# Paired-head score schedule in latent attention: the low-order rope pass now also covers the context logits, and the context steps move

A Trainium2 kernel in Tile, reviewed for correctness before it was run.

## The reference

~~~python
import math
import jax, jax.numpy as jnp
from jax import lax
import numpy as np
D_MODEL = 1024
BATCH = 1
SEQ = 128
DEPTH = 1
DEC_BATCH = 1
DEC_SEQ = 1024
PAST_LEN = 256
GRID_W = 64
EPS = 1e-6
A_HEADS = 4
A_HEAD_DIM = 128
A_WIDTH = A_HEADS * A_HEAD_DIM
CHUNK = 128
MLA_HEADS = 4
QK_NOPE = 128
QK_ROPE = 64
V_HEAD = 128
B_WIDTH = MLA_HEADS * V_HEAD
Q_RANK = 256
KV_RANK = 128
AXIS_PAIRS = QK_ROPE // 4
ROPE_THETA = 10000.0
Q_BLOCK = 128
ATTN_SCALE = 1.0 / math.sqrt(QK_NOPE + QK_ROPE)
IN_WIDTHS = (A_WIDTH, A_WIDTH, A_WIDTH, Q_RANK, KV_RANK, QK_ROPE, B_WIDTH)
IN_WIDTH = 3 * A_WIDTH + Q_RANK + KV_RANK + QK_ROPE + B_WIDTH
MIX_WIDTH = A_WIDTH + B_WIDTH
kernel_name = 'hymba_chunkmlp_mla_diffusion_step'
def _rmsnorm(x, g):
    xf = x.astype(jnp.float32)
    y = xf * lax.rsqrt(jnp.mean(xf * xf, axis=-1, keepdims=True) + EPS)
    return (y * g.astype(jnp.float32)).astype(x.dtype)
def _split_in(z):
    idx = [int(i) for i in np.cumsum(IN_WIDTHS)[:-1]]
    return jnp.split(z, idx, axis=-1)
def _grid_rope(n_tokens, dtype):
    rows = n_tokens // GRID_W
    r, cc = jnp.meshgrid(jnp.arange(rows), jnp.arange(GRID_W), indexing='ij')
    r = r.reshape(-1).astype(jnp.float32)
    cc = cc.reshape(-1).astype(jnp.float32)
    inv = ROPE_THETA ** (-jnp.arange(AXIS_PAIRS, dtype=jnp.float32) / AXIS_PAIRS)
    ang = jnp.concatenate([r[:, None] * inv, cc[:, None] * inv], axis=-1)
    return jnp.cos(ang).astype(dtype), jnp.sin(ang).astype(dtype)
def _rope(x, cos, sin):
    half = QK_ROPE // 2
    x1, x2 = x[..., :half], x[..., half:]
    return jnp.concatenate([x1 * cos - x2 * sin, x1 * sin + x2 * cos], axis=-1)
def _chunk_mlp(u, v, w_s, b_s, g_v):
    B, L, _ = u.shape
    n = L // CHUNK
    u = jax.nn.gelu(u)
    v = _rmsnorm(jax.nn.gelu(v).reshape(B, L, A_HEADS, A_HEAD_DIM), g_v)
    v = v.reshape(B, n, CHUNK, A_HEADS, A_HEAD_DIM)
    mixed = jnp.einsum('hpq,bnqhd->bnphd', w_s, v) + b_s.T[:, :, None]
    return u * mixed.reshape(B, L, A_WIDTH)
def _expand_kv(ckv, w_ukv):
    B, L, _ = ckv.shape
    kv = (ckv @ w_ukv).reshape(B, L, MLA_HEADS, QK_NOPE + V_HEAD)
    return kv[..., :QK_NOPE], kv[..., QK_NOPE:]
def _block_attention(q_nope, q_ropes, key_sets):
    B, Lq, H, _ = q_nope.shape
    nb = Lq // Q_BLOCK
    v_all = jnp.concatenate([ks[2] for ks in key_sets], axis=1)
    def one_block(i):
        s0 = i * Q_BLOCK
        qn = lax.dynamic_slice_in_dim(q_nope, s0, Q_BLOCK, axis=1)
        logits = []
        for qr, (kn, kr, _) in zip(q_ropes, key_sets):
            qrb = lax.dynamic_slice_in_dim(qr, s0, Q_BLOCK, axis=1)
            logits.append(jnp.einsum('bqhn,bkhn->bhqk', qn, kn)
                          + jnp.einsum('bqhr,bkr->bhqk', qrb, kr))
        s = jnp.concatenate(logits, axis=-1).astype(jnp.float32) * ATTN_SCALE
        p = jax.nn.softmax(s, axis=-1).astype(v_all.dtype)
        return jnp.einsum('bhqk,bkhv->bqhv', p, v_all)
    out = lax.map(one_block, jnp.arange(nb))
    return jnp.moveaxis(out, 0, 1).reshape(B, Lq, H * V_HEAD)
def _front(x, cond, norm_g, w_ada, b_ada, w_in, w_s, b_s, g_v, q_norm_g, w_uq, kv_norm_g):
    B, L, _ = x.shape
    mod = jax.nn.silu(cond) @ w_ada + b_ada
    shift, scale, gate = jnp.split(mod[:, None, :], 3, axis=-1)
    h = _rmsnorm(x, norm_g) * (1 + scale) + shift
    u, v, g_a, c_q, c_kv, k_rope, g_b = _split_in(h @ w_in)
    a_out = _chunk_mlp(u, v, w_s, b_s, g_v) * jax.nn.silu(g_a)
    q = (_rmsnorm(c_q, q_norm_g) @ w_uq).reshape(B, L, MLA_HEADS, QK_NOPE + QK_ROPE)
    ckv = _rmsnorm(c_kv, kv_norm_g)
    return gate, a_out, g_b, q[..., :QK_NOPE], q[..., QK_NOPE:], ckv, k_rope
def _back(x, gate, a_out, attn, g_b, w_o):
    y = jnp.concatenate([a_out, attn * jax.nn.silu(g_b)], axis=-1) @ w_o
    return x + gate * y
def setup_inputs(seed: int = 0) -> dict:
    key = jax.random.key(seed)
    ks = jax.random.split(key, 20)
    def nrm(k, shape, scale=1.0):
        return jax.random.normal(k, shape, jnp.float32) * scale
    return {
        'x_prompt': nrm(ks[0], (BATCH, SEQ, D_MODEL)),
        'x_sample': nrm(ks[1], (DEC_BATCH, DEC_SEQ, D_MODEL)),
        'cache_ckv': nrm(ks[2], (DEC_BATCH, DEPTH, PAST_LEN, KV_RANK)),
        'cache_krope': nrm(ks[3], (DEC_BATCH, DEPTH, PAST_LEN, QK_ROPE)),
        'c': nrm(ks[4], (DEC_BATCH, D_MODEL)),
        'c_ctx': nrm(ks[5], (D_MODEL,)),
        'norm_g': 1.0 + nrm(ks[6], (DEPTH, D_MODEL), 0.02),
        'w_ada': nrm(ks[7], (DEPTH, D_MODEL, 3 * D_MODEL), D_MODEL ** -0.5),
        'b_ada': nrm(ks[8], (DEPTH, 3 * D_MODEL), 0.01),
        'w_in': nrm(ks[9], (DEPTH, D_MODEL, IN_WIDTH), D_MODEL ** -0.5),
        'w_s': nrm(ks[10], (DEPTH, A_HEADS, CHUNK, CHUNK), CHUNK ** -0.5),
        'b_s': nrm(ks[11], (DEPTH, A_HEADS, CHUNK), 0.02),
        'g_v': 1.0 + nrm(ks[12], (DEPTH, A_HEADS, A_HEAD_DIM), 0.02),
        'q_norm_g': 1.0 + nrm(ks[13], (DEPTH, Q_RANK), 0.02),
        'w_uq': nrm(ks[14], (DEPTH, Q_RANK, MLA_HEADS * (QK_NOPE + QK_ROPE)), Q_RANK ** -0.5),
        'kv_norm_g': 1.0 + nrm(ks[15], (DEPTH, KV_RANK), 0.02),
        'w_ukv': nrm(ks[16], (DEPTH, KV_RANK, MLA_HEADS * (QK_NOPE + V_HEAD)), KV_RANK ** -0.5),
        'w_o': nrm(ks[17], (DEPTH, MIX_WIDTH, D_MODEL), MIX_WIDTH ** -0.5),
        'final_g': 1.0 + nrm(ks[18], (D_MODEL,), 0.02),
    }
def reference(x_prompt, x_sample, cache_ckv, cache_krope, c, c_ctx, norm_g, w_ada, b_ada,
              w_in, w_s, b_s, g_v, q_norm_g, w_uq, kv_norm_g, w_ukv, w_o, final_g):
    xp, xs = x_prompt, x_sample
    cos, sin = _grid_rope(x_sample.shape[1], x_sample.dtype)
    new_ckv, new_kr = [], []
    for l in range(DEPTH):
        p = (norm_g[l], w_ada[l], b_ada[l], w_in[l], w_s[l], b_s[l], g_v[l],
             q_norm_g[l], w_uq[l], kv_norm_g[l])
        gate, a_out, g_b, qn, qr, ckv, kr = _front(xp, c_ctx[None, :], *p)
        kn, vv = _expand_kv(ckv, w_ukv[l])
        attn = _block_attention(qn, (qr,), ((kn, kr, vv),))
        xp = _back(xp, gate, a_out, attn, g_b, w_o[l])
        new_ckv.append(ckv)
        new_kr.append(kr)
        gate, a_out, g_b, qn, qr, ckv, kr = _front(xs, c, *p)
        kn, vv = _expand_kv(ckv, w_ukv[l])
        ckv_c = cache_ckv[:, l]
        kn_c, v_c = _expand_kv(ckv_c, w_ukv[l])
        kr_c = cache_krope[:, l]
        qr_rot = _rope(qr, cos[:, None, :], sin[:, None, :])
        kr_rot = _rope(kr, cos, sin)
        attn = _block_attention(qn, (qr_rot, qr), ((kn, kr_rot, vv), (kn_c, kr_c, v_c)))
        xs = _back(xs, gate, a_out, attn, g_b, w_o[l])
    y_prompt = _rmsnorm(xp, final_g)
    y_sample = _rmsnorm(xs, final_g)
    return (y_prompt, y_sample, jnp.stack(new_ckv, axis=1), jnp.stack(new_kr, axis=1))
_drawn_inputs = setup_inputs
def setup_inputs(seed=0):
    import zlib
    import numpy as np
    out = dict(_drawn_inputs(seed))
    spreads = {}
    factors = {'cache_ckv': 7.759,
     'cache_krope': 8.0,
     'norm_g': 3.154,
     'b_ada': 5.478,
     'b_s': 65.832,
     'g_v': 73.047,
     'q_norm_g': 23.493,
     'kv_norm_g': 22.283,
     'final_g': 23.186}
    for name, (base, spread) in spreads.items():
        noise = np.random.default_rng([zlib.crc32(name.encode()), seed]).standard_normal(out[name].shape)
        drawn = base * np.exp(spread * noise) if base else spread * noise
        out[name] = __import__('jax').numpy.asarray(drawn.astype(out[name].dtype))
    for name, factor in factors.items():
        out[name] = (out[name] * factor).astype(out[name].dtype)
    return out
~~~

## The kernel before

This version passed the check below.

Parts that the change does not touch are left out, as marked.

~~~python
import math
from contextlib import ExitStack
import concourse.bass as bass
import concourse.tile as tile
from concourse import mybir
from concourse.masks import make_identity
from concourse._compat import with_exitstack
F32 = mybir.dt.float32
F32R = mybir.dt.float32r
BF16 = mybir.dt.bfloat16
I32 = mybir.dt.int32
AF = mybir.ActivationFunctionType
ALU = mybir.AluOpType
AX = mybir.AxisListType
PSUM = bass.MemoryType.PSUM
P = 128
NT = 9
NS = 8
NK = 8
GW = 3 * P
SWITCH = 4
HEADS0 = 5
DL = 3.8
PRE = 2
VLAST = 16
EARLY = 4
EPS = 1e-6
ATTN_SCALE = 1.0 / math.sqrt(192.0)
CTX0 = 9 * P
V67P = 4.0
NLAG = 4
W1 = 8
LOWT = 0.65
PAIRS0 = 7
LARGE = tuple(f"w{k}" for k in range(8))
ORDER12, ORDER3, RAWS = (0, 1, 2), (1, 2, 0), 3
W2 = 0
RH = 4
FT = 2
CUT = 640
LASTP = ((0, 512), (512, 768), (768, 1024))
R2 = 3
FB = 0
W3 = 0
MIXP = 3.0
class Plan:
    def __init__(self):
        self.steps, self.made, self.free, self.resources = [], {}, {}, {}
    def add(self, key, eng, cost, fn, deps=(), prio=5.0, takes=(), gives=(), lag=0.1):
        self.steps.append((prio, len(self.steps), key, eng, cost, fn, tuple(deps), takes, gives, lag))
    def run(self):
        left = sorted(self.steps, key=lambda s: s[:2])
        back = []
        now = 0.0
        self.shares = {"V": 0.0, "G": 0.0}
        while left:
            for b in [b for b in back if b[0] <= now]:
                back.remove(b)
                self.resources[b[1]] += 1
            moved = False
            for s in left:
                _, _, key, engs, cost, fn, deps, takes, gives, lag = s
                when = [(max(self.free[e.upper()], now) + (cost[n] if len(engs) > 1 else cost), n) for n, e in enumerate(engs)]
                eng = engs[min(when)[1]]
                if self.free[eng.upper()] > now + 1e-6 or any(self.made.get(d, 1e9) > now + 1e-6 for d in deps):
                    continue
                if any(self.resources[r] < takes.count(r) for r in takes):
                    continue
                for r in takes:
# ... lines 70 to 98 left out
            if not moved:
                later = [t for t in (*self.free.values(), *self.made.values(), *(b[0] for b in back)) if t > now + 1e-6]
                assert later, [(s[2], [d for d in s[6] if d not in self.made], s[7]) for s in left]
                now = min(later)
    log = []
def f32(ap):
    return ap.bitcast(F32)
@with_exitstack
def tile_hymba_step(ctx: ExitStack, tc: tile.TileContext, I, O):
    nc = tc.nc
    V, S, G, T = nc.vector, nc.scalar, nc.gpsimd, nc.tensor
    def opened(name, bufs=1, space=None, side=None):
# ... lines 111 to 115 left out
        cm = tc.tile_pool(**kw)
# ... lines 117 to 123 left out
    def rsqrt_ops(pool, v, n, tag):
        r = pool.tile([P, n], F32, tag=f"{tag}r", name=f"{tag}r")
        t = pool.tile([P, n], F32, tag=f"{tag}t", name=f"{tag}t")
        w = pool.tile([P, n], F32, tag=f"{tag}w", name=f"{tag}w")
# ... lines 128 to 145 left out
    def rsqrt_paced(pool, ssq, n, width, tag, then):
        v = pool.tile([P, n], F32, tag=f"{tag}v", name=f"{tag}v")
        r, ops = rsqrt_ops(pool, v, n, tag)
        later(0.0, lambda: V.tensor_scalar(v, ssq, 1.0 / width, EPS, op0=ALU.mult, op1=ALU.add))
        for i, op in enumerate(ops):
            later(0.2 * (i + 1), op)
        later(0.2 * (len(ops) + 1), lambda: then(r))
    def mean_eps(pool, ssq, n, width, tag):
        v = pool.tile([P, n], F32, tag=f"{tag}v", name=f"{tag}v")
        V.tensor_scalar(v, ssq, 1.0 / width, EPS, op0=ALU.mult, op1=ALU.add)
        return v
    def passes3(ps, terms):
        n = len(terms)
        for j, (wh, wl, xh, xl) in enumerate(terms):
            T.matmul(ps, wh, xh, start=j == 0, stop=False)
            T.matmul(ps, wh, xl, start=False, stop=False)
            T.matmul(ps, wl, xh, start=False, stop=j == n - 1)
    now = [0.0]
    waiting = []
    def later(dt, fn):
        waiting.append((now[0] + dt, fn))
        waiting.sort(key=lambda w: w[0])
# ... lines 168 to 218 left out
    ident = pc.tile([P, P], F32, tag="ident", name="ident")
    make_identity(nc, ident)
    ones = pc.tile([P, P], F32, tag="ones", name="ones")
    V.memset(ones, 1.0)
    onesr = pc.tile([P, 1], F32R, tag="onesr", name="onesr")
    V.tensor_copy(onesr, ones[:, 0:1])
    cst = pc.tile([P, 64], F32, tag="cst", name="cst")
# ... lines 226 to 231 left out
    at = pc.tile([P, 8, 2, 2], F32, tag="at", name="at")
    gbias = pc.tile([P, 8], F32, tag="gbias", name="gbias")
    V.scalar_tensor_tensor(gbias, badaT[:, :, 1], 1.0, normg, op0=ALU.add, op1=ALU.mult)
    c_gd, gd = opened("gd", space=bass.MemoryType.DRAM)
    gdram = gd.tile([4, 512], F32, tag="gdram", name="gdram")
    scl = pc.tile([P, NT], F32, tag="scl", name="scl")
    nscl = pc.tile([P, NT], F32, tag="nscl", name="nscl")
    mixA = mx.tile([P, 4, NT * P], F32, tag="mixA", name="mixA")
# ... lines 240 to 243 left out
    csp = va.tile([P, 8, 32], F32, tag="csp", name="csp")
# ... lines 245 to 247 left out
    sel = va.tile([P, 2], F32, tag="sel", name="sel")
    V.tensor_reduce(sel, ident.rearrange("p (j c) -> p c j", j=4)[:, 0:2, :], axis=AX.X, op=ALU.add)
    def slot(i, name, shape, dt=F32):
        return (va if i in ("D0", "D1") else vb).tile([P] + shape, dt, tag=i, name=name)
    areas = {(x, y): ht.tile([P, 4, 2, 512], F32R, tag=f"area{x}{y}", name=f"area{x}{y}") for x in range(2) for y in range(2)}
    areap = ht.tile([P, 8, 2, P], F32R, tag="areap", name="areap")
# ... lines 254 to 266 left out
    def load_wv(k):
        wvr[k] = w1.tile([P, 512], F32, tag=f"wr{k % 3}", name=f"wvr{k}")
# ... lines 269 to 280 left out
    def split_w1(k, raw, n, pre):
        both = w1.tile([P, 2, n], F32R, tag=f"w{k}", name=f"{pre}{k}")
        h_, l_ = both[:, 0, :], both[:, 1, :]
        pool_copy(h_, raw)
        G.tensor_tensor(l_, raw, f32(h_), op=ALU.subtract)
        return h_, l_
    def matvec(acc, chunk, cond, k0=0):
        for i, rows in enumerate(chunk):
            kk = k0 + i
            sc = cs[:, cond, kk : kk + 1]
# ... lines 291 to 294 left out
    def load_ada(k):
        out = []
        both = slot(f"D{k % 3}", f"ada{k}", [8, 256])
        for hf_ in range(2):
            nc.sync.dma_start(both[:, 4 * hf_ : 4 * hf_ + 4, :], I["ada_ss"][k][:, hf_ * 4 : hf_ * 4 + 4, :])
        return [both[:, i, :] for i in range(8)]
    mps, rowsb = {}, {}
    def mod_rows(k):
        mps[k] = psa.tile([P, 512], F32, tag="acc", name=f"mod{k}")
# ... lines 304 to 307 left out
    def mod_copy(k, e=None):
        rowsb[k] = vb.tile([P, 256], F32, tag="acc", name=f"rows{k}", bufs=2)
# ... lines 310 to 319 left out
    def transposes(k, ts_, ps):
        for j, t in enumerate(ts_):
            T.transpose(ps[:, j * P : (j + 1) * P], x_block(t, k), ident)
    turns = [0]
    def modulate(k, c0, c1, ps, cond, hf=None, low=None):
        w = c1 - c0
        if hf is None:
            hf = w1.tile([P, 512], F32, tag=f"hf{turns[0] % 3}", name=f"hf{k}{c0}")
# ... lines 328 to 330 left out
        S.activation(hf[:, :w], ps, AF.Identity, bias=at[:, k, cond, 0:1], scale=at[:, k, cond, 1:2])
        if low is None:
            lo_of(lo, hf[:, :w], hi)
        else:
            low.append(lambda: lo_of(lo, hf[:, :w], hi))
    def v_terms(k, t, acc):
        a, b = h_of(k, t)
# ... lines 338 to 345 left out
    kvg = mc.tile([P, P], F32, tag="kvg", name="kvg")
    vacc = {}
    xps = {}
    def square(eng, t, out):
        junk = vb.tile([P, 1024], BF16, tag="junk" if eng is S else "junkV", name=f"junk{t}")
# ... lines 351 to 363 left out
    def first_stats(ts_, engs):
        ssq = vb.tile([P, 3], F32, tag="ssq", name=f"ssq{ts_[0]}", bufs=2)
        for j, t in enumerate(ts_):
            square(engs[j], t, ssq[:, j : j + 1])
        return rsqrt(vb, mean_eps(vb, ssq, 3, 1024.0, "x3"), 3, "x3")
    def h_pe(k, n):
        ts_ = ((0, 1, 2, 3), (4, 5), (0, 1, 2), (3, 4, 5))[n]
        xps[k, n] = pst.tile([P, 512], F32, tag="t", name=f"xT{k}{n}")
# ... lines 372 to 379 left out
    with tc.manual_schedule(engines=engines):
        warm = psa.tile([P, 512], F32, tag="acc", name="warm")
# ... lines 382 to 397 left out
        for t in range(5):
            vacc[t] = psa.tile([P, 512], F32, tag="acc", name=f"vacc{t}")
        r0 = first_stats([0, 1, 2], (S, V, S))
        for j, eng in enumerate((S, V, V)):
            scale_x(eng, j, r0[:, j : j + 1])
        wvh[0], wvl[0] = split_w1(0, wvr[0], 512, "v")
# ... lines 404 to 408 left out
        ssq1 = vb.tile([P, 3], F32, tag="ssq", name="ssq3", bufs=2)
# ... lines 410 to 437 left out
        for k in range(2, NK):
# ... lines 439 to 461 left out
            if k == 5:
                ssq2 = vb.tile([P, 3], F32, tag="ssq", name="ssq6", bufs=2)
                for j, eng in enumerate((S, V, V)):
                    square(eng, 6 + j, ssq2[:, j : j + 1])
            if k == 6:
# ... lines 467 to 473 left out
    mixB = mb.tile([P, 4, NT * P], F32, tag="mixB", name="mixB")
    c_zr, zr = opened("zr", side="right")
    zraw = zr.tile([P, NT, 448], F32, tag="zraw", name="zraw")
    ssz = zr.tile([P, NT, 2], F32, tag="ssz", name="ssz")
    wsT = vc.tile([P, 4, P], F32, tag="wsT", name="wsT")
    bsb = vc.tile([P, 4, P], F32, tag="bsb", name="bsb")
# ... lines 480 to 485 left out
    MP = 3, 3, 3, 3
    MQ = 1.2, 1.2, 0.5, 0.5
    VG, COST = "vG", (0.72, 1.25)
    VG2, COST2, HIGH2 = "v", 1.25, (1.05, 1.3)
    LOWL = 0.4
    SG, HIGH = "SG", (0.62, 0.75)
# ... lines 492 to 495 left out
    def place_for(key, name, shape, dt=F32):
        held[key] = larges.pop(0) if math.prod(shape) > 512 else places.pop(0)
        return w1.tile([P] + shape, dt, tag=held[key], name=name)
# ... lines 499 to 503 left out
    def bank(pool, tag, name):
        return pool.tile([P, 512], F32, tag=tag, name=name)
    def rsqrt_steps(key, pool, ssq, n, width, tag, prio, deps):
        cell = {}
        def begin():
            v = pool.tile([P, n], F32, tag=f"{tag}v", name=f"{tag}v")
# ... lines 510 to 518 left out
    def post_steps(ts_):
        n, t0 = len(ts_), ts_[0]
        def gelu(t):
            if t == t0:
                ssv[t0] = vc.tile([P, 3, 4], F32, tag="ssv", name=f"ssv{t}", bufs=2)
            gv[t] = vc.tile([P, 4, P], F32, tag="gv", name=f"gv{t}", bufs=3)
            S.activation(gv[t], vacc[t].rearrange("p (h d) -> p h d", h=4), AF.Gelu_apprx_tanh)
        def squares(t, j):
            junk = vc.tile([P, 512], BF16, tag="junk", name=f"junkv{t}")
# ... lines 528 to 551 left out
    def h_steps(k, prio):
        low, cell = [], {}
        def pe():
            hps[k] = bank(pst, "t", f"h2{k}")
            transposes(k, (6, 7, 8), hps[k])
        def part(c0, c1, cond):
            hf = place_for(("hf", k, cond), f"hf2{k}{cond}", [512])
            modulate(k, c0, c1, hps[k][:, c0 - 6 * P : c1 - 6 * P], cond, hf, low)
# ... lines 560 to 577 left out
    def wq_steps(k):
# ... lines 579 to 581 left out
        def high():
# ... lines 583 to 589 left out
            pool_copy(wqh[k], wq_raw[k][:, :448])
        def low():
            lo_of(wql[k], wq_raw[k][:, :448], wqh[k])
            leave(("wqr", k))
# ... lines 594 to 603 left out
    def z_steps(t, prio):
# ... lines 605 to 612 left out
        def squares():
            j1 = sm.tile([P, 256], BF16, tag="j1", name=f"j1{t}", bufs=1)
# ... lines 615 to 625 left out
    def gate_steps(j):
        cell = {}
        def load(i):
            cell[i] = vc.tile([P, 4, 256], F32, tag="ada", name=f"adag{j}{i}")
# ... lines 630 to 635 left out
        def bias():
            cell["r"] = vc.tile([2, 256], F32, tag="grow", name=f"grow{j}")
# ... lines 638 to 649 left out
    NJ = 6
    HALF = (slice(0, 512), slice(512, 1024))
    A11, A12, A21, A22 = areas[0, 0], areas[0, 1], areas[1, 0], areas[1, 1]
    MOVING = {1: A11, 2: A12, 5: A21, 6: A11, 3: A12, 7: A21, 4: A22}
    SEQ = [(ph, q) for q in ORDER12 for ph in (1, 2)] + [(ph, q) for q in (0, 1, 2) for ph in (5, 6)]
    SEQ += [(ph, q) for q in ORDER3 for ph in ("b", 3)] + [(ph, q) for q in (0, 1, 2) for ph in (7, 4)]
    NEEDS = {1: ((0, 0),), 2: ((1, 0),), 5: ((0, 0), (0, 1)), 6: ((1, 1),), "b": ((0, 1),), 3: ((1, 1),), 7: ((1, 1), (0, 1)), 4: ("t", (1, 0))}
# ... lines 657 to 660 left out
    t2d = gd.tile([3, P, 1024], F32, tag="t2d", name="t2d")
# ... lines 662 to 674 left out
    def weight_steps(ph, q, prio):
# ... lines 676 to 709 left out
        def high(e):
            wop[ph, q] = [place_for((i, ph, q), f"wop{i}{ph}{q}", [2, 4, P], F32R) for i in range(2)]
            rounded(e, wop[ph, q][0], src())
        def low():
            lo_of(wop[ph, q][1], src(), wop[ph, q][0])
            leave(*gone)
# ... lines 716 to 721 left out
    CHAIN = {1: 1, 2: 1, 5: 5, 6: 6, 7: 7, 4: 7, 3: 3}
    FIRST = (1, 5, 6, 7, 3)
# ... lines 724 to 751 left out
    def own_tile(j, name):
        return pools["b0" if j < 2 else "b1"].tile([P, 512], F32, tag=f"{name}{j}", name=f"{name}{j}")
# ... lines 754 to 802 left out
    def sum_steps():
        for g in range(2):
# ... lines 805 to 811 left out
            def made(d, tag):
                d[g] = pools["b2"].tile([P, 2, 512], F32, tag=f"{tag}{g}", name=f"{tag}{g}")
                return d[g]
            made = lambda d, tag, g=g: d.setdefault(g, None) or d.__setitem__(g, pools["b2"].tile([P, 2, 512], F32, tag=f"{tag}{g}", name=f"{tag}{g}")) or d[g]
# ... lines 816 to 832 left out
    PART = {1: (0, 0), 2: (0, 1), "b": (1, 0), 3: (1, 1)}
# ... lines 834 to 868 left out
    QN = {0: areas[0, 1], 1: areas[1, 0]}
    QR = {0: areas[0, 0], 1: areas[1, 1]}
# ... lines 871 to 878 left out
    def stat_steps():
        cell = {}
        def begin():
            v = cell["v"] = zr.tile([P, NT, 2], F32, tag="zv", name="zv")
# ... lines 883 to 929 left out
    def rope_setup():
# ... lines 931 to 937 left out
        def hi(q):
            if q == 0:
                both = place_for("wrb", "wrb", [2, 2, 256], F32R)
                rp["wrh"], rp["wrl"] = both[:, 0], both[:, 1]
            S.activation(rp["wrh"][:, q, :], rp["raw"][:, q, :], AF.Copy, scale=qgT[:, q : q + 1])
        def lo(q):
# ... lines 944 to 953 left out
    def cq_steps(t0, n):
        cell = {}
        cols = slice(t0 * P, (t0 + n) * P)
        def pe():
            cell["ps"] = ps = bank(pst, "t", f"cqT{t0}")
# ... lines 959 to 966 left out
    def pieces(c0, c1):
        out = []
        for x, (a, b) in enumerate(((0, 512), (512, 1024), (1024, 1152))):
            lo, hi = max(a, c0), min(b, c1)
            if lo < hi:
                out.append((lo - c0, hi - c0, x, lo - a, hi - a))
        return out
    def qn_steps(c0, c1, h, prio, deps):
        cell = {}
        gc = slice(c0, c1)
        def pe():
            cell["ps"] = ps = bank(psa, "acc", f"qn{c0}{h}")
# ... lines 979 to 997 left out
    def qr_steps(t0, n, prio, deps):
# ... lines 999 to 1003 left out
        def pe():
            cell["ps"] = ps = bank(psa, "acc", f"qr{t0}")
            for x in range(n):
                cols = slice((t0 + x) * P, (t0 + x + 1) * P)
                passes3(ps[:, 256 * x : 256 * x + 256], [(zq["cqh"][:, q, cols], zq["cql"][:, q, cols], rp["wrh"][:, q, :], rp["wrl"][:, q, :]) for q in range(2)])
        def heads4():
# ... lines 1010 to 1018 left out
        def cross(e, i):
            if i == 0:
                cell["r2"] = place_for(("r2", t0), f"r2{t0}", [n, 4, 64])
            a, b = (slice(0, 32), slice(32, 64))[:: 1 if i == 0 else -1]
            e.tensor_tensor(cell["r2"][..., a], cell["un"][..., b], table(1)[..., a], op=ALU.mult)
        def add(e):
            e.tensor_tensor(cell["r1"], cell["r1"], cell["r2"], op=ALU.add)
            leave(("r2", t0))
        def tr(x):
            srcs = [cell["un"]] if last else [cell["r1"], cell["un"]]
            cell[x] = tp = bank(psa, "acc", f"qrT{t0 + x}")
            for s_, src in enumerate(srcs):
                for pr in range(2):
                    w = (2 * s_ + pr) * P
                    T.transpose(tp[:, w : w + P], src[:, x, 2 * pr : 2 * pr + 2, :].rearrange("p h r -> p (h r)"), ident)
            if x == n - 1 and not kept:
                leave(("r1", t0))
        def dst(x, par, part):
            t = t0 + x
            rows = slice(64 * par, 64 * par + 64) if part == 0 else slice(64 - 64 * par, 128 - 64 * par)
            if last:
                d = sixteen[:, 8:12, :]
# ... lines 1041 to 1046 left out
        key = f"qr{t0}"
        half = (0.2 + 0.13 * n, 0.25 + 0.22 * n)
        step(f"{key}p", "T", 0.72 * n, pe, ["ro0", "ro1", f"cq{t0}"], prio, takes=("psa",))
        step(f"{key}c", "S", 0.2 + 0.21 * n, copy, [f"{key}p"], QRV, gives=("psa",) if last else ())
        if not last:
            step(f"{key}t", "V", 0.2 + 0.25 * n, turn, [f"{key}p", f"{key}c", "rt", *([f"qr{t0 - 4}T{n - 1}"] if kept else [])], QRV, takes=() if kept else ("slot",), gives=("psa",))
            step(f"{key}x", VG, half, lambda e: cross(e, 0), [f"{key}c", "rt"], QRV, takes=("r2", "slot"))
            step(f"{key}y", VG, half, lambda e: cross(e, 1), [f"{key}x!"], QRV)
            step(f"{key}z", VG, (0.2 + 0.25 * n, 0.25 + 0.45 * n), add, [f"{key}x", f"{key}y", f"{key}t"], QRV - 0.1, gives=("r2", "slot"))
        for x in range(n):
# ... lines 1057 to 1073 left out
    def ropek_steps(t0, n):
        cell = {}
        ts_ = slice(t0, t0 + n)
        def kr(c0, c1):
            return zraw[:, ts_, 384 + c0 : 384 + c1]
# ... lines 1079 to 1094 left out
    def key_steps(t0, n, kind, prio):
        cell = {}
        sl = slice(t0 * P, (t0 + n) * P)
        def pe():
            cell["ps"] = ps = bank(psa, "acc", f"kT{t0}{kind}")
            for i in range(n):
                src = zraw[:, t0 + i, 256:384] if kind == 0 else kd[t0][:, i, :, :].rearrange("p a r -> p (a r)")
                T.transpose(ps[:, i * P : (i + 1) * P], src, ident)
        dh, dl = (lambda: keyt["kch" if kind == 0 else "krh"][:, sl]), (lambda: keyt["kcl" if kind == 0 else "krl"][:, sl])
        key = f"k{kind}{t0}"
        deps = [f"kvn{t}" for t in range(t0, t0 + n)] if kind == 0 else [f"kd{t0}"]
# ... lines 1106 to 1113 left out
    def open2():
        closed(pools["cb2"])
        zq["c"], p_ = opened("zp", side="right")
        for n in ("cqh", "cql"):
            zq[n] = p_.tile([P, 2, NT * P], F32R, tag=n, name=n)
    def open3():
        closed(pools["cb0"])
        zq["cw"], p_ = opened("zw", side="right")
        for n in ("wfh", "wfl"):
            zq[n] = p_.tile([P, 2, 4, P], F32R, tag=n, name=n)
    def open4():
# ... lines 1125 to 1128 left out
        zq["ctx"] = p_.tile([P, 3, 256], F32, tag="ctxr", name="ctxr")
        nc.sync.dma_start(zq["ctx"], I["ctx"])
    def open5():
        keyt["c"], kv_ = opened("kv", side="left")
        keyt["p"] = kv_
        keyt["wuv"] = kv_.tile([P, 4, P], F32, tag="wuv", name="wuv")
        nc.sync.dma_start(keyt["wuv"], I["w_uv"])
        for n in ("kch", "kcl", "krh", "krl"):
            keyt[n] = kv_.tile([P, 11 * P], F32R, tag=n, name=n)
        for n in ("vh", "vl"):
            keyt[n] = kv_.tile([P, 11, P], F32R, tag=n, name=n)
    def ctx_steps():
        for i, (a, b) in enumerate((("kch", "kcl"), ("krh", "krl"))):
            step(f"xk{i}h", "G", 0.45, lambda a=a, i=i: pool_copy(keyt[a][:, CTX0:], zq["ctx"][:, i, :]), ["open5"], 1.5)
            step(f"xk{i}", "G", 0.8, lambda a=a, b=b, i=i: G.tensor_tensor(keyt[b][:, CTX0:], zq["ctx"][:, i, :], f32(keyt[a][:, CTX0:]), op=ALU.subtract), [f"xk{i}h"], 1.5)
        cv = lambda n: keyt[n][:, 9:, :].rearrange("p a r -> p (a r)")
        step("xvh", "G", 0.45, lambda: pool_copy(cv("vh"), zq["ctx"][:, 2, :]), ["open5"], 7)
        step("xv", "G", 0.8, lambda: G.tensor_tensor(cv("vl"), zq["ctx"][:, 2, :], f32(cv("vh")), op=ALU.subtract), ["xvh"], 7)
        for t0, n in ((0, 4), (4, 4), (8, 1)):
            vs_ = slice(t0, t0 + n)
            kn = zraw[:, vs_, 256:384]
            step(f"vv{t0}h", "G", 0.15 + 0.13 * n, lambda vs_=vs_, kn=kn: pool_copy(keyt["vh"][:, vs_, :], kn), ["open5", f"kvn{t0 + n - 1}"], 7 + t0)
            step(f"vv{t0}", "G", 0.2 + 0.28 * n, lambda vs_=vs_, kn=kn: G.tensor_tensor(keyt["vl"][:, vs_, :], kn, f32(keyt["vh"][:, vs_, :]), op=ALU.subtract), [f"vv{t0}h"], 7 + t0)
    with tc.manual_schedule(engines=engines):
# ... lines 1153 to 1178 left out
        exchange("xback", [f"w3{ORDER3[-1]}"], ("wop",), ("raw",))
        for n, (ph, q) in enumerate(SEQ):
            weight_steps(ph, q, 1.6 + 0.01 * n)
            if ph != "b":
# ... lines 1183 to 1193 left out
        step("open3", "X", 0.0, open3, ["open2", *(f"{n}{j}" for j in range(2) for n in ("c4", "c7", "c21m", "c22m", "c12m"))], 0)
        for n, key in enumerate(("w72", "ws42", "w42", "w42", "w42", "wx42", "wx42")):
            exchange(f"xl{n}", [key], ("large",), ("slot",), 1)
        for i in range(2):
# ... lines 1198 to 1201 left out
        QNP = 19.95
# ... lines 1203 to 1218 left out
        qr_steps(NS, 1, 19.9, prompt_done)
        for n, (t0, c) in enumerate(((0, 4), (4, 4), (8, 1))):
            key_steps(t0, c, 0, 19.3 + 0.05 * n)
            key_steps(t0, c, 1, 19.3 + 0.05 * n)
        warm_e = sm.tile([P, 1], F32, tag="warm", name="warm_e", bufs=1)
        step("exp", "S", 1.5, lambda: S.activation(warm_e, ones[:, 0:1], AF.Exp), [*(f"c12{j}" for j in range(NJ)), *(f"c21{j}" for j in range(NJ)), *(f"c22{j}" for j in range(NJ)), *(f"pa{q}{c}" for q in range(3) for c in range(2))], 5)
        plan.run()
    kch, kcl, krh, krl, vh, vl = (keyt[n] for n in ("kch", "kcl", "krh", "krl", "vh", "vl"))
    c_kv, kv, wuv = keyt["c"], keyt["p"], keyt["wuv"]
    closed(zq["c2"])
# ... lines 1229 to 1238 left out
    def room_for_parts(t, name):
        i = parts_made[0] % 4
        parts_made[0] += 1
        if t < SWITCH:
            a = ex.tile([P, 512], F32R, tag=f"ph{i}", name=f"ph{name}")
            b = ex.tile([P, 512], F32R, tag="pl", name=f"pl{name}") if i == 3 else None
# ... lines 1245 to 1247 left out
        if i < 3:
            b = ap_.tile([P, 512], F32R, tag=f"pl{i}", name=f"pl{name}", bufs=1)
        return a, b
    es = {}
    s2 = pss.tile([P, 2, 256], F32, tag="s2", name="s2", bufs=1)
    owed = []
    def softmax(t, h, lat_, con_):
        first = 1 <= 4 * t + h <= HEADS0
        m = sm.tile([P, 2], F32, tag="m", name=f"m{t}{h}", bufs=3)
        nb = sm.tile([P, 1], F32, tag="nb", name=f"nb{t}{h}", bufs=3)
        su = sm.tile([P, 2], F32, tag="su", name=f"su{t}{h}", bufs=3)
        rs = sm.tile([P, 1], F32, tag="rs", name=f"rs{t}{h}", bufs=3)
        e = ap_.tile([P, 1280], F32, tag="e", name=f"e{t}{h}", bufs=8)
        es[t, h] = e
        def start():
            V.tensor_reduce(m[:, 0:1], lat_, axis=AX.X, op=ALU.max)
        def shift():
            V.tensor_reduce(m[:, 1:2], con_, axis=AX.X, op=ALU.max)
            V.scalar_tensor_tensor(nb, m[:, 0:1], m[:, 1:2], nscl[:, t : t + 1], op0=ALU.max, op1=ALU.mult)
            later(0.6, exps)
            later(1.3, lambda: spare_lo(1))
            while owed:
                owed.pop()()
        def exps():
            for i, (src, sl) in enumerate(((con_, slice(1024, 1280)), (lat_, slice(0, 1024)))):
                S.activation(e[:, sl], src, AF.Exp, bias=nb, scale=scl[:, t : t + 1], accum_out=su[:, i : i + 1])
            if first:
                owed.append(divide)
                later(DL, lambda: owed.remove(divide) or divide() if divide in owed else None)
            else:
                later(1.9, divide)
        def divide():
            V.tensor_tensor(rs, su[:, 0:1], su[:, 1:2], op=ALU.add)
# ... lines 1281 to 1284 left out
            spare_lo(1)
        return start, shift
    def logits(ps, qs, sl, low=0):
        qh_, ql_, qr_ = qs
        T.matmul(ps, qh_, kch[:, sl], start=low >= 0, stop=False)
        T.matmul(ps, qh_, kcl[:, sl], start=False, stop=False)
        T.matmul(ps, ql_, kch[:, sl], start=False, stop=False)
        T.matmul(ps, qr_, krh[:, sl], start=False, stop=low < 0)
        if low == 0:
            T.matmul(ps, qr_, krl[:, sl], start=False, stop=True)
    def score_steps(t, h):
        a, b, rot, unrot = q_of(t, h)
        c_ = s2[:, h % 2, :]
        cell = {}
        def lat(half):
            if half == 0:
                cell["s"] = pss.tile([P, 2, 512], F32, tag="s1", name=f"s1{t}{h}", bufs=2)
            logits(cell["s"][:, half, :], (a, b, rot), slice(half * 512, half * 512 + 512))
            if half == 1:
                cell["start"], cell["shift"] = softmax(t, h, cell["s"].rearrange("p a c -> p (a c)"), c_)
                later(1.2, cell["start"])
        def con():
            logits(c_, (a, b, unrot), slice(CTX0, CTX0 + 256))
            later(0.7, cell["shift"])
        return [(1.08, lambda: lat(0)), (1.08, lambda: lat(1)), (0.55, con)]
    def score_pair(one, two):
        both = (one, two)
        qs = [q_of(*th) for th in both]
        cells = ({}, {})
        def banks(i):
            cells[i]["s"] = pss.tile([P, 2, 512], F32, tag="s1", name="s1{}{}".format(*both[i]), bufs=2)
        def lat(i, half):
            if i == 0 and half == 0:
                banks(0)
            logits(cells[i]["s"][:, half, :], qs[i][:3], slice(half * 512, half * 512 + 512), (1, -1)[i])
            if i == 1 and half == 1:
                full(1)
        def full(i):
            t, h = both[i]
            cells[i]["start"], cells[i]["shift"] = softmax(t, h, cells[i]["s"].rearrange("p a c -> p (a c)"), s2[:, h % 2, :])
            later(1.2 if i else 0.9, cells[i]["start"])
        def low():
            banks(1)
            for half in range(2):
                for i in range(2):
                    r = slice(64 * (both[i][1] % 2), 64 * (both[i][1] % 2) + 64)
                    T.matmul(cells[i]["s"][:, half, :], qs[i][2][r], krl[r, half * 512 : half * 512 + 512], start=i == 1, stop=i == 0)
            full(0)
        def con(i):
            logits(s2[:, both[i][1] % 2, :], (*qs[i][:2], qs[i][3]), slice(CTX0, CTX0 + 256))
            later(0.7, cells[i]["shift"])
        return [(0.93, lambda: lat(0, 0)), (0.93, lambda: lat(0, 1)), (LOWT, low), (0.55, lambda: con(0)), (0.93, lambda: lat(1, 0)), (0.93, lambda: lat(1, 1)), (0.55, lambda: con(1))]
    def scores(a, b):
        out = []
        while a < b:
            n = 2 if PAIRS0 <= a < b - 1 else 1
            out += score_pair(*heads[a : a + 2]) if n == 2 else score_steps(*heads[a])
            a += n
        return out
    otile = {}
    def value_steps(t):
        kts = list(range(8)) + [9, 10]
        n = len(kts)
        pts = {}
        def tr(c):
            need(*[("e", t, h) for h in range(4)])
            ps = pst.tile([P, 512], F32, tag="t", name=f"pT{t}_{c}")
            for h in range(4):
                T.transpose(ps[:, h * P : (h + 1) * P], es[t, h][:, c * P : (c + 1) * P], ident)
            ph, pl = room_for_parts(t, f"{t}_{c}")
            later(0.5, lambda: S.copy(ph, ps))
            def low():
                lo_of(pl, ps, ph)
                made.add(("p", t, c))
                if tail:
                    spare_hi(1)
                    spare_lo(1)
            later(1.15, low)
            pts[c] = (ph, pl)
        def av(c):
            need(("p", t, c))
            if c == 0:
                otile[t] = pso.tile([P, 512], F32, tag="o", name=f"o{t}")
            ph, pl = pts[c]
            kt = kts[c]
            T.matmul(otile[t], vh[:, kt, :], ph, start=c == 0, stop=False)
            T.matmul(otile[t], vh[:, kt, :], pl, start=False, stop=False)
            T.matmul(otile[t], vl[:, kt, :], ph, start=False, stop=c == n - 1)
        cell = {}
        def fin1():
            cell["os"] = ap_.tile([P, 512], F32, tag="os", name=f"os{t}", bufs=1)
            def out():
                S.copy(cell["os"], otile[t])
                made.add(("o", t))
            later(0.1, out)
        def fin2():
            need(("o", t))
            ps = pst.tile([P, 512], F32, tag="t", name=f"at{t}")
            for h in range(4):
                T.matmul(ps[:, h * P : (h + 1) * P], wuv[:, h, :], cell["os"][:, h * P : (h + 1) * P], start=True, stop=True)
            d = mixB[:, :, t * P : (t + 1) * P]
            later(0.6, lambda: V.tensor_tensor(d, d, ps.rearrange("p (h c) -> p h c", h=4), op=ALU.mult))
        return n, tr, av, fin1, fin2
    woh, wol = {}, {}
# ... lines 1389 to 1393 left out
    def split_job(hi, lo, key):
        def low():
            lo()
            made.add(key)
        def high():
            hi()
            later(1.6, lambda: los.append(low))
        his.append(high)
    def spare_hi(n):
# ... lines 1403 to 1413 left out
    def next_load():
# ... lines 1415 to 1417 left out
        if k < 4:
            raw_free[0] = False
            r = wo.tile([P, 1024], F32, tag="wor", name=f"wor{k}", bufs=1)
        else:
            r = ap_.tile([P, 1280], F32, tag="e", name=f"wor{k}", bufs=8)[:, :1024]
        nc.sync.dma_start(r, I["w_o"][k])
        def low(c_):
            lo_of(lo[:, c_], r[:, c_], hi[:, c_])
            if c_.start and k < 4:
                raw_free[0] = True
                next_load()
        def ready():
            for i in range(2):
                c_ = slice(i * 512, i * 512 + 512)
                split_job(lambda c_=c_: pool_copy(hi[:, c_], r[:, c_]), lambda c_=c_: low(c_), ("w", k, i))
        later(3.5, ready)
        next_load()
    def wo_need(k):
# ... lines 1436 to 1445 left out
    LEAD = 2
    def own_steps():
        ks = slice(NS * P, NT * P)
        four = lambda ap: ap.rearrange("p (h c) -> p h c", h=4)
        cell = {}
        def score():
            ps = cell["s"] = pso.tile([P, 512], F32, tag="o", name="s8")
            for h in range(4):
                a, b, _, unrot = q_of(NS, h)
                logits(ps[:, h * P : (h + 1) * P], (a, b, unrot), ks)
            later(1.3, shift)
        def shift():
            e = cell["e"] = ex.tile([P, 512], F32, tag="e8", name="e8")
            m = sm.tile([P, 4], F32, tag="m8", name="m8", bufs=1)
            nb = cell["nb"] = sm.tile([P, 4], F32, tag="nb8", name="nb8", bufs=1)
            su = cell["su"] = sm.tile([P, 4], F32, tag="su8", name="su8", bufs=1)
            V.tensor_reduce(m, four(cell["s"]), axis=AX.X, op=ALU.max)
            V.tensor_scalar(nb, m, nscl[:, NS : NS + 1], None, op0=ALU.mult)
            for h in range(4):
                c_ = slice(h * P, (h + 1) * P)
                S.activation(e[:, c_], cell["s"][:, c_], AF.Exp, bias=nb[:, h : h + 1], scale=scl[:, NS : NS + 1], accum_out=su[:, h : h + 1])
            later(2.0, divide)
        def divide():
            rs = sm.tile([P, 4], F32, tag="rs8", name="rs8", bufs=1)
# ... lines 1470 to 1473 left out
        def tr():
            need("e8")
            ps = pst.tile([P, 512], F32, tag="t", name="pT8")
            for h in range(4):
                T.transpose(ps[:, h * P : (h + 1) * P], cell["e"][:, h * P : (h + 1) * P], ident)
            cell["ph"], cell["pl"] = room_for_parts(0, "8")
            later(0.5, lambda: S.copy(cell["ph"], ps))
            def low():
                lo_of(cell["pl"], ps, cell["ph"])
                made.add("p8")
            later(1.15, low)
        def av():
            need("p8")
            o = cell["o"] = pso.tile([P, 512], F32, tag="o", name="o8")
# ... lines 1488 to 1490 left out
            cell["os"] = ap_.tile([P, 512], F32, tag="os", name="os8", bufs=1)
            def out():
                S.copy(cell["os"], o)
                made.add("o8")
            later(0.8, out)
        def up():
            need("o8")
            ps = pst.tile([P, 512], F32, tag="t", name="at8")
            for h in range(4):
                T.matmul(ps[:, h * P : (h + 1) * P], wuv[:, h, :], cell["os"][:, h * P : (h + 1) * P], start=True, stop=True)
            d = mixB[:, :, NS * P : NT * P]
            later(1.0, lambda: V.tensor_tensor(d, d, four(ps), op=ALU.mult))
        return [(1.1, score), (0.45, tr), (0.65, av), (0.85, up)]
    heads = [(t, h) for t in range(NS) for h in range(4)]
    LAG = 2
# ... lines 1506 to 1529 left out
    with tc.manual_schedule(engines=engines):
        mh, ml, xr, wps = {}, {}, {}, {}
        tail = []
        def mix_tiles(t):
            mh[t] = flat_p[len(mh) % 2].rearrange("p (c q) -> p c q", c=8)
            ml[t] = wo.tile([P, 8, P], F32R, tag="ml", name=f"ml{t}", bufs=2)
            sl = slice(t * P, (t + 1) * P)
            return [(mh[t][:, 4 * i : 4 * i + 4, :], ml[t][:, 4 * i : 4 * i + 4, :], src[:, :, sl]) for i, src in enumerate((mixA, mixB))]
        def mix_split(t):
            for hi, lo, src in mix_tiles(t):
                S.copy(hi, src)
                lo_of(lo, src, hi)
        def mix_jobs(t):
            for i, (hi, lo, src) in enumerate(mix_tiles(t)):
                split_job(lambda hi=hi, src=src: pool_copy(hi, src), lambda hi=hi, lo=lo, src=src: lo_of(lo, src, hi), ("m", t, i))
        def out_terms(t, ps, c0, c1, ks):
# ... lines 1546 to 1575 left out
        for t in (8, 0):
            wps[t] = [psw.tile([P, 512], F32, tag="w", name=f"w{t}{i}") for i in range(2)]
        def load_xr(t):
            xr[t] = ep.tile([P, 1024], F32, tag="xr", name=f"xr{t}", bufs=4)
# ... lines 1580 to 1591 left out
    fg = ep.tile([P, 1024], F32, tag="fg", name="fg")
    nc.sync.dma_start(fg, I["final_g"].broadcast_to([P, 1024]))
    gate = {}
    for cond in (1, 0):
        gate[cond] = ep.tile([P, 4, 256], F32, tag=f"gate{cond}", name=f"gate{cond}")
        nc.sync.dma_start(gate[cond], gdram.rearrange("j (c r) -> c j r", c=2)[cond : cond + 1].broadcast_to([P, 4, 256]))
    def finish(t, parts):
        y = ep.tile([P, 1024], F32, tag="y", name=f"y{t}", bufs=2)
        gt = gate[0 if t < NS else 1].rearrange("p j r -> p (j r)")
        n = len(parts)
        ss = sm.tile([P, 4], F32, tag="fss", name=f"fss{t}")
        for j, (ps, c0, c1) in enumerate(parts):
            V.tensor_tensor(y[:, c0:c1], ps, gt[:, c0:c1], op=ALU.mult)
            V.tensor_tensor(y[:, c0:c1], y[:, c0:c1], xr[t][:, c0:c1], op=ALU.add)
            S.activation(xr[t][:, c0:c1], y[:, c0:c1], AF.Square, accum_out=ss[:, j : j + 1])
        s1 = sm.tile([P, 1], F32, tag="fs1", name=f"fs1{t}")
# ... lines 1608 to 1612 left out
    def finish_last(t, parts):
        y = ep.tile([P, 1024], F32, tag="y", name=f"y{t}", bufs=2)
        z = ep.tile([P, 1024], F32, tag="xr", name=f"z{t}", bufs=4)
        gt = gate[0].rearrange("p j r -> p (j r)")
        ss = sm.tile([P, 4], F32, tag="fss", name=f"fss{t}")
        junk = sm.tile([P, 256], BF16, tag="j1", name="jf", bufs=1)
        v = sm.tile([P, 1], F32, tag="fv", name=f"fv{t}")
        v0 = sm.tile([P, 1], F32, tag="fs1", name=f"fs1{t}")
        n = len(parts)
        for j, (ps, c0, c1) in enumerate(parts):
            V.tensor_tensor(y[:, c0:c1], ps, gt[:, c0:c1], op=ALU.mult)
            V.tensor_tensor(y[:, c0:c1], y[:, c0:c1], xr[t][:, c0:c1], op=ALU.add)
# ... lines 1625 to 1633 left out
        root = sm.tile([P, 1], F32, tag="ft", name="root")
        r = sm.tile([P, 1], F32, tag="fr", name="rlast")
        u = sm.tile([P, 1], F32, tag="fw", name="ulast")
# ... lines 1637 to 1653 left out
    for n, t in enumerate(worder):
# ... lines 1655 to 1658 left out
        last = n + 1 == len(worder)
        parts = []
        for i, (c0, c1) in enumerate(LASTP if last else ((0, 512), (512, 1024))):
            ps = psw.tile([P, 512], F32, tag="w", name=f"w{t}{i}")[:, : c1 - c0]
            out_terms(t, ps, c0, c1, range(NK))
            parts.append((ps, c0, c1))
        (finish_last if last else finish)(t, parts)
    closed(c_ep)
    closed(c_wo)
# ... lines 1668 to 1728 left out
_ORDERED = {mybir.EngineType.SP}
_OUTS = {"y": (NT, P, 1024), "new_ckv": (P, P), "new_krope": (P, 64)}
def kernel(**inputs):
# ... lines 1732 to 1735 left out
    I = {k: nc.dram_tensor(f"in_{k}", v.shape, mybir.dt.from_np(v.dtype), kind="ExternalInput").ap() for k, v in lay.items()}
    O = {k: nc.dram_tensor(f"out_{k}", s, F32, kind="ExternalOutput").ap() for k, s in _OUTS.items()}
# ... lines 1738 to 1748 left out
~~~

## The change

For a pair of heads of opposite parity, the low-order rope product needs only 64 contraction rows per head, so the two heads' matmuls can run side by side in two row groups of the PE array. The change extends this from the 1024 latent columns to the 256 context columns. The first head's context group opens in `con(0)`, which now runs before `low`, and closes inside `low`. The second head's context group opens inside `low` and closes in `con(1)`. The order of the six matmuls keeps the shared context bank from being hit by both row groups at once, and step costs and the softmax shift are retimed to match.

~~~diff
--- before.py
+++ after.py
@@ -29,9 +29,9 @@
 CTX0 = 9 * P
 V67P = 4.0
 NLAG = 4
 W1 = 8
-LOWT = 0.65
+LOWT = 0.86
 PAIRS0 = 7
 LARGE = tuple(f"w{k}" for k in range(8))
 ORDER12, ORDER3, RAWS = (0, 1, 2), (1, 2, 0), 3
 W2 = 0
@@ -1324,17 +1324,23 @@
             cells[i]["start"], cells[i]["shift"] = softmax(t, h, cells[i]["s"].rearrange("p a c -> p (a c)"), s2[:, h % 2, :])
             later(1.2 if i else 0.9, cells[i]["start"])
         def low():
             banks(1)
-            for half in range(2):
-                for i in range(2):
+            for parts in ((0, 0), (2, 1), (1, 2)):
+                for i, part in enumerate(parts):
                     r = slice(64 * (both[i][1] % 2), 64 * (both[i][1] % 2) + 64)
-                    T.matmul(cells[i]["s"][:, half, :], qs[i][2][r], krl[r, half * 512 : half * 512 + 512], start=i == 1, stop=i == 0)
+                    if part < 2:
+                        out, q, c_ = cells[i]["s"][:, part, :], qs[i][2], slice(part * 512, part * 512 + 512)
+                    else:
+                        out, q, c_ = s2[:, both[i][1] % 2, :], qs[i][3], slice(CTX0, CTX0 + 256)
+                    T.matmul(out, q[r], krl[r, c_], start=i == 1, stop=i == 0)
             full(0)
+            later(1.5, cells[0]["shift"])
         def con(i):
-            logits(s2[:, both[i][1] % 2, :], (*qs[i][:2], qs[i][3]), slice(CTX0, CTX0 + 256))
-            later(0.7, cells[i]["shift"])
-        return [(0.93, lambda: lat(0, 0)), (0.93, lambda: lat(0, 1)), (LOWT, low), (0.55, lambda: con(0)), (0.93, lambda: lat(1, 0)), (0.93, lambda: lat(1, 1)), (0.55, lambda: con(1))]
+            logits(s2[:, both[i][1] % 2, :], (*qs[i][:2], qs[i][3]), slice(CTX0, CTX0 + 256), (1, -1)[i])
+            if i:
+                later(0.7, cells[1]["shift"])
+        return [(0.93, lambda: lat(0, 0)), (0.93, lambda: lat(0, 1)), (0.47, lambda: con(0)), (LOWT, low), (0.93, lambda: lat(1, 0)), (0.93, lambda: lat(1, 1)), (0.47, lambda: con(1))]
     def scores(a, b):
         out = []
         while a < b:
             n = 2 if PAIRS0 <= a < b - 1 else 1
~~~

## The check

The check is the build for the chip, then a run in the instruction-level simulator with its race detector on. The run must end, and the outputs must be finite and agree with the reference within bounds. The ways it can end:

A. it passes
B. a data race: two accesses to the same memory (SBUF, PSUM or DRAM) that nothing orders, a PSUM bank conflict among them
C. a semaphore race: a wait that different increments can meet, or an increment or clear that is not ordered with a wait and can change what the wait sees
D. deadlock or hang: instructions wait on each other for ever, whether the build finds the cycle, the simulator stops, or the run times out
E. NaN or inf turns up in an output or on the way
F. wrong values: finite, but they differ from the reference by more than the check allows
G. a read of memory that was never written or still holds another tile's data, or an access out of bounds
H. the build refuses the kernel: no space, an operand or instruction that the hardware rules do not allow, or a check of the builder such as low-precision accumulation
I. the chip stops the program with an error

## The review, before the run

**Start and stop flags.**
- `logits(..., low=1)` for head 0 gives `start=True` on the first matmul, `stop=False` on the fourth, and no fifth. `low` then adds part 2 with `start=False, stop=True`.
- Head 1 gets part 2 with `start=True, stop=False`. `con(1)` with `low=-1` then never starts and stops on its last matmul.
- Over `((0, 0), (2, 1), (1, 2))`, head 0 covers parts 0, 2, 1 and head 1 covers 0, 1, 2. Each part occurs once.

**The shared bank `s2`; this deserves the least trust.** `s2` is `[P, 2, 256]` F32, which is 2 KiB or exactly one bank holding both heads. By the Trainium skill's page on PSUM, a start clears the written-bits of the whole bank, not only its own columns.
- Head 1's start is the sixth matmul and head 0's closing matmul is the third, so head 0 has nothing left to add. The cleared bits do not touch its data.
- No other start lands in `s2` between the sixth matmul and `con(1)`. The next pair's `con(0)` comes after it, so head 1's bits stay set.
- Reversed, this order would have lost head 0's sum.

**Two row groups, one bank.** The third and sixth matmuls write `s2` from different row groups. Each row group's stream is 512, 256, 512 columns for head 0 and 512, 512, 256 for head 1. Head 0's part ends near column 768 and head 1's begins near 1024. The neighbours in each round write different banks.

**Reads beside an open group.** Head 0's `shift` and `exps` read its half of `s2` while head 1's group is open in the same bank. Tile orders accesses to one bank of one tensor, so these reads wait for the sixth matmul and `con(1)` waits for the reads. The columns are disjoint. The remaining risk is a simulator rule against reading a bank with an open group.

**Trace order of deferred work, with `low` at L.** Value steps in between only add time.
- Head 0: `start` at L+0.9, `shift` at L+1.5, `exps` at L+2.1.
- `lat(1, 0)` is at L+0.86, `lat(1, 1)` at L+1.79 and `con(1)` at L+2.72.
- Head 1: `start` at L+2.99, `shift` at L+3.42, `exps` at L+4.02.
- The next pair begins at L+3.19, after head 0's `exps`, so the `s1` slot taken by `banks(0)` has no reader still to come.
- Its `con(0)` is at L+5.05 and its `low` at L+5.52, after head 1's `exps`. The second `s1` slot and both halves of `s2` are free.
- From a single head to a pair, with the single `con` at T: its `exps` come at T+1.3, the pair's `con(0)` at T+2.41 and `low` at T+2.88. This is safe.
- From a pair to a single head, the single `con` falls near L+5.35. This is safe.

**Closures.** `cells[0]["shift"]` exists only after `full(0)`. `con(0)` no longer uses it, and `low` schedules it after `full(0)`. `cells[1]["shift"]` is made in `lat(1, 1)`, before `con(1)`.

**Operands.**
- `qs[i][3][r]` takes the 64 rows at `64 * par`. `dst(x, par, part)` puts part 0 there and part 1 in the other half; it has no rotated/unrotated argument, so both most likely share the layout that the rotated pass already relies on.
- `krl` has 11·128 columns, and `CTX0 + 256` equals 11·128. `xk1` fills that range.
- `q[r]` and `krl[r, c_]` start at the same partition. The output is 256 columns in one bank.

**Numerics.** Head 0 and head 1 lose only the low-times-low rope term on context columns, as the latent columns already did.

**Slots and waits.** `m`, `nb`, `su` and `rs` have three buffers and are still made in head order. A pair still has seven steps and costs 5.52 against 5.47, so the rest of the schedule hardly moves. Every new wait is on an earlier instruction, so no cycle appears.

Chances: A 0.76, B 0.06, C 0.01, D 0.04, E 0.01, F 0.05, G 0.04, H 0.03, I 0.00.

Forecast: A

## The result

The version failed with a data race.

~~~text
PsumBankConflict: PSUM bank conflict (core 0): PE WRITE(s2_3035) and the earlier PE WRITE(s2_3035) both use PSUM bank 3, partitions 0-31, and nothing orders them: the earlier instruction is PE instruction #1740 and engine PE is only synchronized with PE instructions through #1708. PSUM collision: two Tensor Engine matmuls from different row tiles (stationary operands at SBUF partitions 64 and 0, tiling mode 64x128) write the same PSUM bank quadrant (partitions 0-127 and 0-127) without ordering. The PE array runs different row tiles of one tiling mode concurrently; on trn2 this is NRT error 1004 (PSUM_COLLISION) at 4 or more fp32 columns per matmul and silently wrong sums at 1-2 columns. Order the two with a semaphore wait, or put them on different banks. (neuron-cc's scheduler fences such pairs, in a pass concourse does not run; Tile serializes the accesses to each PSUM bank.)
Prior Instruction I-3391 :  PE Matmult out=[dt.float32@s2_3035_set+256:[[512, 128], [1, 256]]] in=[dt.float32r@krl_2836_set+91264:[[1408, 64], [1, 256]], dt.float32r@area00_112_set+265856:[[4096, 64], [1, 128]]] start_tensor_calc=False stop_tensor_calc=True tile_size=(64, 128) tile_position=(64, 0) 
Current Instruction I-3394 :  PE Matmult out=[dt.float32@s2_3035_set:[[512, 128], [1, 256]]] in=[dt.float32r@krl_2836_set+1152:[[1408, 64], [1, 256]], dt.float32r@area00_112_set+2304:[[4096, 64], [1, 128]]] start_tensor_calc=True stop_tensor_calc=False tile_size=(64, 128) tile_position=(0, 0)  update:S[PE_49]++1
~~~

## Why

**The lines.** Both heads' context scores live in one tile, `s2 = pss.tile([P, 2, 256], F32, tag="s2", name="s2", bufs=1)`. It holds 2 · 256 · 4 = 2048 bytes per partition, which is one PSUM bank. The new `low` walks `for parts in ((0, 0), (2, 1), (1, 2))` and sends part 2 of both heads to `s2[:, both[i][1] % 2, :]`. Each matmul uses only the 64 rows `r` of its head, and the pair's two heads have opposite parity. They therefore sit in different row tiles of the PE array.

**Counting the six matmuls of `low`:**
1. head 0, part 0, first half of its `s1`
2. head 1, part 0, first half of its `s1`
3. head 0, part 2, `s2`, `start=False`, `stop=True`
4. head 1, part 1, second half of its `s1`
5. head 0, part 1, second half of its `s1`
6. head 1, part 2, `s2`, `start=True`, `stop=False`

The message matches numbers 3 and 6. The prior instruction writes `s2_3035_set+256`, reads `krl` at row 64 and has `tile_position=(64, 0)`, with start False and stop True. That is a first head of odd `h`. The current one writes `s2_3035_set` at offset 0 with `tile_position=(0, 0)`, start True and stop False, which is the second head, of even `h`. The names I-3391 and I-3394 are three apart, as 3 and 6 are.

Both write bank 3 on all 128 partitions. The columns are disjoint, but the rule goes by bank and quadrant. PE has been synchronized with itself only through #1708, before the earlier write at #1740. Different row tiles of one mode may run at once, so issue order on PE does not order the two. Numbers 4 and 5 add no wait on number 3. The loop order only puts distance between the two writes.

**Why the version before passed.** Its `low` wrote each head's own `s1` tile, and each half of that tile is a bank of its own. The context's low-order term ran in `logits` as `T.matmul(ps, qr_, krl[:, sl], ...)` over all 128 rows, so `s2` never met two row tiles.

**Repair.** None is shown. One that keeps the design gives each head its own bank (not run): `s2 = pss.tile([P, 2, 512], ...)`, with every use cut to the first 256 columns. The message names this cure ("put them on different banks"), and the latent part already works that way. It should cure this fault, because numbers 3 and 6 would then write different banks. It needs one more bank. `s1` and `s2` already take five of the eight, and the lines that size the other pools are left out, so whether one is free is not known.

The other cure the message names is a semaphore wait on number 3 before number 6 (not run). Failing both, the context steps can go back to `logits` with all 128 rows. That is the version before, which passed.

**No part in the fault.** `LOWT`, the two `0.47` costs and the moved `later(1.5, cells[0]["shift"])` only place work. The start and stop flags count out correctly. The order of part 2 would matter for the written-bits, but it is not what the tool objected to.

**Not settled.** The message says Tile serializes accesses to a PSUM bank, yet no wait stands between these two. Whether that is because both are on PE, or because of `tc.manual_schedule`, is not shown. Whether the values would have been right is not shown either. A pair's part 2 matmuls take the same path every time, so the other pairs are likely exposed too, but the run stopped at one.

## On a chip

It can do harm: the Trainium skill's page on PSUM says that two TensorE writes from different row tiles of one tiling mode into one bank and quadrant raise error 1004 at four or more fp32 columns, and here each has 256. Whether these two would really overlap is not shown: matmuls 4 and 5 stand between them, and the skill's page on TensorE reports matmuls starting and ending in program order, so they may miss each other by timing alone. No wait guarantees it.

## The review in hindsight

The review found the exact pair and let it go. It wrote "The third and sixth matmuls write `s2` from different row groups" and then "Head 0's part ends near column 768 and head 1's begins near 1024. The neighbours in each round write different banks."

That step treats stream lengths as an ordering. It assumes that the two row groups start their streams together and keep pace, and that a gap of 256 columns is a guarantee. No line makes it one. Between the third and sixth matmuls there is only PE work, with no read by another engine, and the tool found no wait that covers the third.

The review also relied on "Tile orders accesses to one bank of one tensor" for the softmax readers. It did not ask whether that puts a wait between two PE instructions.

Most of the facts needed were already in the review. It sized `s2` as one bank and saw that the operands' rows start at `64 * par`. The remaining question was which instruction waits on the third matmul before the sixth, and the code of `low` writes no such wait. Unless Tile adds one, which the review did not ask, the rule on row tiles sharing a bank, which it never applied, gives B.

The checks of the start and stop flags and of the written-bits agree with the code and with the flags in the message.

## What to carry to other kernels

When a change splits matmuls into row tiles, list every PSUM bank that each row tile writes. Two row tiles of one tiling mode in the same bank and quadrant need a semaphore wait or an explicit drain between them, or separate banks, even when their columns are disjoint and both are issued on PE. Distance in issue order or in streamed columns is not an ordering. A tile that packs two small accumulators into one bank needs this check first.
